# A change to a kernel

A Trainium2 kernel in raw Bass. Each change is traced through the code before it is run; then its result is given, and at the end why.

## The inputs

From the reference program:

~~~python
D_MODEL = 2048
BATCH = 1
SEQ = 512
DEPTH = 1
GRID_W = 64
CTX_LEN = 256
D_MIX = D_MODEL
D_FOURIER = D_MIX // 2
N_FOURIER_GROUPS = 4
FOURIER_GROUP = D_FOURIER // N_FOURIER_GROUPS
D_LRU = D_MIX - D_FOURIER
N_LRU_HEADS = 8
LRU_HEAD = D_LRU // N_LRU_HEADS
LRU_CONV = 4
LRU_C = 8.0
D_FF = 5632
FFN_CONV = 3
N_MOD = 6
EPS = 1e-6
POS_BASE = 10000.0
kernel_name = "hybrid_fourier_rglru_dit_block"
_drawn_inputs = setup_inputs
def setup_inputs(seed: int = 0) -> dict:
    key = jax.random.key(seed)
    ks = jax.random.split(key, 32)
    f32 = jnp.float32
    nrm = lambda k, shape, s: jax.random.normal(k, shape, f32) * s
    u = jax.random.uniform(ks[16], (DEPTH, 2, D_LRU), f32, 0.9, 0.999)
    a_base = u ** (1.0 / LRU_C)
    lam = jnp.log(a_base) - jnp.log1p(-a_base)
    return {
        "x": nrm(ks[0], (BATCH, SEQ, D_MODEL), 1.0),
        "c": nrm(ks[1], (BATCH, D_MODEL), 1.0),
        "ctx": nrm(ks[2], (BATCH, CTX_LEN, D_MODEL), 1.0),
        "c_ctx": nrm(ks[3], (D_MODEL,), 1.0),
        "w_ada": nrm(ks[4], (DEPTH, D_MODEL, N_MOD * D_MODEL), 0.5 * D_MODEL ** -0.5),
        "b_ada": nrm(ks[5], (DEPTH, N_MOD * D_MODEL), 0.01),
        "g_mix_pre": 1.0 + nrm(ks[6], (DEPTH, D_MODEL), 0.02),
        "g_mix_post": 1.0 + nrm(ks[7], (DEPTH, D_MODEL), 0.02),
        "g_ffn_pre": 1.0 + nrm(ks[8], (DEPTH, D_MODEL), 0.02),
        "g_ffn_post": 1.0 + nrm(ks[9], (DEPTH, D_MODEL), 0.02),
        "w_in": nrm(ks[10], (DEPTH, D_MODEL, D_FOURIER + 2 * D_LRU), D_MODEL ** -0.5),
        "conv_lru_w": nrm(ks[11], (DEPTH, LRU_CONV, D_LRU), LRU_CONV ** -0.5),
        "conv_lru_b": nrm(ks[12], (DEPTH, D_LRU), 0.01),
        "w_rec_gate": nrm(ks[13], (DEPTH, 2, N_LRU_HEADS, LRU_HEAD, LRU_HEAD), LRU_HEAD ** -0.5),
        "b_rec_gate": nrm(ks[14], (DEPTH, 2, D_LRU), 0.01),
        "w_in_gate": nrm(ks[15], (DEPTH, 2, N_LRU_HEADS, LRU_HEAD, LRU_HEAD), LRU_HEAD ** -0.5),
        "b_in_gate": nrm(ks[17], (DEPTH, 2, D_LRU), 0.01),
        "lru_lambda": lam,
        "w_fourier": nrm(ks[18], (DEPTH, N_FOURIER_GROUPS, FOURIER_GROUP, FOURIER_GROUP), FOURIER_GROUP ** -0.5),
        "b_fourier": nrm(ks[19], (DEPTH, D_FOURIER), 0.01),
        "w_out": nrm(ks[20], (DEPTH, D_MIX, D_MODEL), D_MIX ** -0.5),
        "w_up": nrm(ks[21], (DEPTH, D_MODEL, 2 * D_FF), D_MODEL ** -0.5),
        "conv_ffn_w": nrm(ks[22], (DEPTH, FFN_CONV, 2 * D_FF), FFN_CONV ** -0.5),
        "conv_ffn_b": nrm(ks[23], (DEPTH, 2 * D_FF), 0.01),
        "w_down": nrm(ks[24], (DEPTH, D_FF, D_MODEL), D_FF ** -0.5),
    }
def setup_inputs(seed=0):
    import zlib
    import numpy as np
    out = dict(_drawn_inputs(seed))
    spreads = {}
    factors = {'ctx': 5.817,
     'b_ada': 4.136,
     'g_mix_pre': 7.998,
     'g_mix_post': 8.0,
     'g_ffn_pre': 24.392,
     'g_ffn_post': 31.977,
     'conv_lru_b': 8.0,
     'b_rec_gate': 64.0,
     'b_in_gate': 64.0,
     'b_fourier': 64.0,
     'conv_ffn_b': 49.079}
    for name, (base, spread) in spreads.items():
        noise = np.random.default_rng([zlib.crc32(name.encode()), seed]).standard_normal(out[name].shape)
        drawn = base * np.exp(spread * noise) if base else spread * noise
        out[name] = __import__('jax').numpy.asarray(drawn.astype(out[name].dtype))
    for name, factor in factors.items():
        out[name] = (out[name] * factor).astype(out[name].dtype)
    return out
~~~

## The kernel

This version passes the check below. Parts that the changes do not touch are left out, as marked.

~~~python
from contextlib import ExitStack
import numpy as np
import concourse.bass as bass
from concourse import mybir
F32 = mybir.dt.float32
F32R = mybir.dt.float32r
ALU = mybir.AluOpType
ACT = mybir.ActivationFunctionType
ds = bass.ds
P = 128
D = 2048
KT = D // P
L = 512
C = 256
GRID = 64
HEADS = 8
GROUPS = 4
GW = 256
FT = 5632 // P
CH = 4
NCH = FT // CH
UNIT = 8 * P
NFREQ = L // 2 + 2
EPS = 1e-6
RING = 5
# ... lines 26 to 37 left out
UP, DOWN = {}, {}
# ... lines 39 to 41 left out
for _c in range(NCH):
    for _p in range(CH):
        if _c == 0 and _p < FIRST:
            continue
        UP[_c, _p] = _n
        _n += 4
        if _p == 0 and _c > 0:
            DOWN[_c - 1] = _n
# ... lines 50 to 55 stand in the diff
    COUNT[_n] = _n + 1 - sum(_d <= _n for _d in DOWN_TILE)
AFTER_OUT = {0: (), 1: (), 2: (OUT_H[4][1],), 3: OUT_H[5]}
for _m in range(4, KT):
    AFTER_OUT[_m] = (OUT_H[_m][0] + 4, OUT_H[_m][0] + 5)
AFTER_OUT[KT - 2] = (FFN0, FFN0 + 1, FFN0 + 2)
AFTER_OUT[KT - 1] = ()
# ... lines 62 to 66 left out
COLS = (0, 1, 2, 4, 3, 6, 7)
STRIPS = 5
EARLY = 8
# ... lines 70 to 90 left out
PAR = {}
NPAR = 0
for _name, _n in (("ones", P), ("ident", P), ("pick", 4), ("quarters", 4), ("cond", 2 * KT), ("b_ada", 6 * KT), ("g_mix_pre", KT), ("g_mix_post", KT),
# ... lines 94 to 97 left out
LATE = {}
# ... lines 99 to 104 left out
class Chain:
    def __init__(self, eng, sem):
        self.eng, self.sem, self.k = eng, sem, 0
    def step(self, ins):
        ins.then_inc(self.sem, 1)
        self.k += 1
    def wait(self):
        self.eng.wait_ge(self.sem, self.k)
def build(nc, x_t, ctx_t, par_d, late_d, stream, ada0, adabg, gates_d, tabs_d, wf_d, out_t):
    ctx = ExitStack()
    with ctx:
        def sem(name):
            return ctx.enter_context(nc.semaphore(name))
        def sbuf(stack, name, shape, dt=F32, side=None):
            return stack.enter_context(nc.sbuf_tensor(name, shape, dt, side=side))
        def twice(stack, raw, name, shape):
            with ExitStack() as s:
                first = sbuf(s, raw, shape)
# ... lines 123 to 129 left out
        eps = sbuf(ctx, "eps", [P, 1])
        decay = sbuf(ctx, "decay", [P, 3, 2 * HEADS])
        tot = sbuf(ctx, "tot", [P, 24])
        late_raw, h_hi = twice(ctx, "late_raw", "h_hi", [P, KT, L])
        x0, h_lo = twice(ctx, "x0", "h_lo", [P, KT, L])
        w_raw, w_lo = twice(ctx, "w_raw", "w_lo", [P, RING, UNIT])
        w_hi = sbuf(ctx, "w_hi", [P, RING, UNIT], F32R)
        def pcol(name, a=0, n=None):
            at, width = PAR[name]
            return par[:, ds(at + a, width if n is None else n)]
        def lcol(t, name, a=0, n=None):
            at, width = LATE[name]
            return t[:, ds(at + a, width if n is None else n)]
        def tile(t, k, a=0, b=L):
            return t[:, ds(k * L + a, b - a)]
        ones, ident, pick, quarters = pcol("ones"), pcol("ident"), pcol("pick"), pcol("quarters")
        gain_x, gain_c, gain_y, gain_f, gain_d = (gain[:, KT * i:KT * i + KT] for i in range(5))
# ... lines 147 to 193 left out
        x1 = sbuf(fin, "x1", [P, KT, L])
        acc = sbuf(fin, "acc", [P, KT * L])
# ... lines 196 to 203 left out
        mixer.close()
        with ExitStack() as s:
            cg = sbuf(s, "cg", [P, 2, L])
            cv = sbuf(s, "cv", [P, L])
            ss2 = sbuf(s, "ss2", [P, L])
# ... lines 209 to 214 stand in the diff
            if i < EARLY:
                return acc[:, ds((12 + 2 * (i % 2)) * L, 2 * L)]
            first = KT // 2 + 2 * ((i - EARLY) % 4)
            half_of = x0 if i < EARLY + 4 else late_raw
            return half_of[:, first:first + 2, :].rearrange("p k l -> p (k l)")
        def ada_acc(n):
            return (ada_acc1 if n == 3 else ada_acc0)[:, :]
        bank = [ctx.enter_context(nc.psum_tensor(f"bank{i}", [P, 512], F32)) for i in range(8)]
# ... lines 223 to 228 stand in the diff
        hi_done, lo_done, unit_used, down_done = sem("hi_done"), sem("lo_done"), sem("unit_used"), sem("down_done")
        a0_used, rows_copied, turned, mod_made = sem("a0_used"), sem("rows_copied"), sem("turned"), sem("mod_made")
        ada_eaten, ada_summed, ada_read = sem("ada_eaten"), sem("ada_summed"), sem("ada_read")
        act_chain, dve_chain = sem("act_chain"), sem("dve_chain")
        csig_done, csil_done, exp_lam, decay_done = sem("csig_done"), sem("csil_done"), sem("exp_lam"), sem("decay_done")
        x_posed, sq_done, sq_added = sem("x_posed"), sem("sq_done"), sem("sq_added")
# ... lines 235 to 239 left out
        xz_added, diag_made, spread = sem("xz_added"), sem("diag_made"), sem("spread")
# ... lines 241 to 243 left out
        totals, std_done, rms_done = sem("totals"), sem("std_done"), sem("rms_done")
# ... lines 245 to 255 left out
        m_done, m_rounded, m_split = sem("m_done"), sem("m_rounded"), sem("m_split")
        nyq_done, nyq_read = sem("nyq_done"), sem("nyq_read")
        p_done, p_rounded, p_split = sem("p_done"), sem("p_rounded"), sem("p_split")
        yf_done, yf_read = sem("yf_done"), sem("yf_read")
        yc_rounded, yc_ready, y_copied = sem("yc_rounded"), sem("yc_ready"), sem("y_copied")
        h2_pre, h2_rounded, h2_ready = (sem(n) for n in ("h2_pre", "h2_rounded", "h2_ready"))
# ... lines 262 to 267 stand in the diff
            return unit_used, COUNT[n]
        def positions(x, tables, k, n):
            piece = x[:, k:k + n, :].rearrange("p k (r c) -> p k r c", c=GRID)
            if k < KT // 2:
                rows = L // GRID
                pos = lcol(tables, "row_pos", rows * k, rows * n).rearrange("p (k r o) -> p k r o", k=n, o=1)
            else:
                pos = lcol(tables, "col_pos", GRID * (k - KT // 2), GRID * n).rearrange("p (k o c) -> p k o c", k=n, o=1)
            return piece, piece, pos.broadcast_to([P, n, L // GRID, GRID])
# ... lines 277 to 279 left out
        UG_BANK = [1, 6, 1, 1, 1, 1, 1, 1]
        UF_BANK = [0, 1, 3, 2, 4, 0, 1, 3]
        M_BANK, P_BANK, Y_BANK = (6, 7), (5, 2), ((5, 2), (6, 7))
        OUT_BANK = (0, 1, 3, 4)
        def UP_BANK(n):
            return ((0, 1), (3, 4), (2, 7), (5, 6))[n] if n < CH else (2 * (n % 2), 2 * (n % 2) + 1)
# ... lines 286 to 294 stand in the diff
                sp.dma_start(ada0_raw[:, u % A0SLOTS, :], ada0[u]).then_inc(a0_in[u % A0SLOTS], 16)
            sp.dma_start(par[:, :], par_d).then_inc(par_in, 16)
            sp.dma_start(pos0[:, :], late_d[:, 0:NPOS]).then_inc(pos_in, 16)
            for i in range(4):
                sp.dma_start(x0[:, 4 * i:4 * i + 4, :], x_t[:, 4 * i:4 * i + 4, :]).then_inc(x_in[i], 16)
            for i in range(2):
                sp.dma_start(c0[:, 8 * i:8 * i + 8, :], ctx_t[:, 8 * i:8 * i + 8, :]).then_inc(c_in[i], 16)
# ... lines 302 to 307 left out
            for h in range(HEADS):
                if h > 0:
                    sp.wait_ge(gates_done, 2 * h)
                sp.dma_start(g_raw[:, :], gates_d[h]).then_inc(gate_in, 16)
                for n in range(SLOT0 + 4 * h + 4, SLOT0 + 4 * h + 8):
                    load_unit(n)
            def load_strip(i):
                if i >= EARLY:
                    if i == EARLY:
                        sp.wait_ge(*used(OUT_H[KT - 1][1]))
                    sp.dma_start(strip_raw(i), adabg[STRIPS * KT + i]).then_inc(strip_late[i - EARLY], 16)
                else:
                    if i > 1:
                        sp.wait_ge(strip_used, i - 1)
                    sp.dma_start(strip_raw(i), adabg[STRIPS * KT + i]).then_inc(strip_in[i % 2], 16)
            for n in range(SLOT0 + 4 * HEADS + 4, UNITS):
                load_unit(n)
                if n in STRIPS_AT:
                    if n == OUT_H[4][1]:
# ... lines 327 to 336 stand in the diff
                for q in range(first, stop):
                    slot, _, before = ADA_RING[q]
                    if before >= 0:
                        pool.wait_ge(ada_eaten, before + 1)
                    if q == FFN_ADA * KT:
# ... lines 342 to 349 left out
            pool.wait_ge(*used(UX[7][1]))
# ... lines 351 to 365 left out
            for i in range(4):
                pool.dma_start(x1[:, 4 * i:4 * i + 4, :], x_t[:, 4 * i:4 * i + 4, :]).then_inc(x1_in[i], 16)
                load_ada(ADA_LOAD[i], ADA_LOAD[i + 1])
            load_ada(ADA_LOAD[4], len(COLS) * KT)
        @block.scalar
        def _(act):
            chain = Chain(act, act_chain)
# ... lines 373 to 380 stand in the diff
                a.activation(dst, src, ACT.Square).then_inc(sq_done, 1)
            def std(b, rms):
                a.activation(rms, b[:, 0:rms.shape[-1]], ACT.Sqrt, bias=eps[:, :], scale=1.0 / D).then_inc(std_done, 1)
            act.wait_ge(par_in, 16)
            a.activation(csil[:, :], pcol("cond"), ACT.Sigmoid).then_inc(csig_done, 1)
            chain.step(a.activation(decay[:, 0, :], pcol("lam"), ACT.Abs))
            chain.wait()
            a.activation(decay[:, 1, :], decay[:, 0, :], ACT.Exp, scale=-1.0).then_inc(exp_lam, 1)
# ... lines 389 to 394 left out
            for k in range(KT):
                act.wait_ge(x_posed, k // 4 + 1)
                square(sq0[:, k % 2, :], x0[:, k, :], k)
# ... lines 398 to 403 left out
            act.wait_ge(sq_added, KT)
            std(bank[0], ss_x[:, :])
            a.activation(sq0[:, 0, :], bank[0][:, :], ACT.Copy).then_inc(x_total, 1)
            act.wait_ge(totals0, 2)
            std(bank[1], ss_c[:, :])
            def copy_rows(c):
# ... lines 410 to 412 left out
                a.activation(ada_rows[:, :], bank[5][:, 0:2 * P], ACT.Copy).then_inc(rows_copied, 1)
            def round_h(c):
                for k in range(2 * c, 2 * c + 2):
                    act.wait_ge(h_pre, 2 * k + 1)
                    a.activation(h_hi[:, k, :], x0[:, k, :], ACT.Identity, bias=mod_x[:, k:k + 1]).then_inc(h_rounded, 1)
                    act.wait_ge(h_pre, 2 * k + 2)
                    a.activation(hc_hi[:, k, :], c0[:, k, :], ACT.Identity, bias=mod_c[:, k:k + 1]).then_inc(h_rounded, 1)
            hi(0)
            for c in range(NADA):
                copy_rows(c)
                round_h(c)
                hi(c + 1)
            def gelu(h):
                if h < 2:
                    act.wait_ge(first_ug, h + 1)
                else:
                    act.wait_ge(*used(UG[h][1]))
                a.activation(tile(y_lru, h), bank[UG_BANK[h]][:, :], ACT.Gelu_apprx_tanh).then_inc(gelu_done, 1)
            def seeds(h):
                taps, bias = pcol("lru_conv_w", h * 4 + 2, 1), pcol("lru_conv_b", h, 1)
                act.wait_ge(*used(UX[h][1]))
# ... lines 434 to 436 left out
                a.activation(xc[:, h % 2, C:C + L], bx[:, :], ACT.Identity, bias=bias, scale=taps).then_inc(xc_seed, 1)
                a.activation(xc[:, h % 2, 0:C], bc[:, 0:C], ACT.Identity, bias=bias, scale=taps).then_inc(xc_seed, 1)
            def sigmoids(h, d):
# ... lines 440 to 446 left out
                a.activation(lru_i[:, d, 0:C], bank[7][:, C:2 * C], ACT.Sigmoid, bias=bi).then_inc(gates_read, 1)
            def exps(h):
                chain.wait()
# ... lines 450 to 454 left out
                for d in range(2):
                    a.activation(lru_r[:, d, :], lru_r[:, d, :], ACT.Exp,
                                 scale=decay[:, 2, 2 * h + d:2 * h + d + 1]).then_inc(exp_done, 1)
            def roots(h):
                for d in range(2):
                    act.wait_ge(gap_done, 2 * h + d + 1)
                    a.activation(lru_u[:, d, :], lru_u[:, d, :], ACT.Sqrt).then_inc(root_done, 1)
            def copy_uf(n):
                act.wait_ge(*used(UF[n] + 1))
                a.activation(tile(y_four, n), bank[UF_BANK[n]][:, :], ACT.Copy).then_inc(uf_copied, 1)
            def round_wf(g):
# ... lines 466 to 468 left out
                a.activation(wf_hi[:, :, :], wf_raw[:, :, :], ACT.Copy).then_inc(wf_hi_done, 1)
# ... lines 470 to 474 left out
            for h in range(HEADS):
# ... lines 476 to 479 left out
                a.activation(xc_hi[:, :], xc[:, h % 2, :], ACT.Copy).then_inc(xc_round, 1)
# ... lines 481 to 484 left out
                a.activation(g_hi[:, :], g_raw[:, :], ACT.Copy).then_inc(gate_hi, 1)
# ... lines 486 to 495 left out
                if h == 7:
                    act.wait_ge(chan_in, 32)
                    a.activation(chan_hi[:, :, :], chan_raw[:, :, :], ACT.Copy).then_inc(chan_hi_done, 1)
# ... lines 499 to 505 left out
            def round_eo(n):
# ... lines 507 to 510 left out
                a.activation(eo_hi[:, n % 2, :, :], eo[:, :, :], ACT.Copy).then_inc(eo_rounded, 1)
            def round_m(g):
# ... lines 513 to 515 left out
                for t in range(2):
                    a.activation(m_hi[:, t, :], bank[M_BANK[t]][:, :], ACT.Copy).then_inc(m_rounded, 1)
            def round_p(g):
# ... lines 519 to 521 left out
                for t in range(2):
                    a.activation(p_hi[:, t, :], bank[P_BANK[t]][:, :], ACT.Copy).then_inc(p_rounded, 1)
            def round_yc(n):
# ... lines 525 to 527 left out
                a.activation(h_hi[:, n, :], src, ACT.Copy).then_inc(yc_rounded, 1)
# ... lines 529 to 542 left out
            a.activation(tok_hi[:, :, :], tok_raw[:, :, :], ACT.Copy).then_inc(tok_hi_done, 1)
# ... lines 544 to 552 left out
            act.wait_ge(*used(UF[7] + 1))
# ... lines 554 to 581 left out
            def out_tile(m):
                act.wait_ge(*used(OUT_H[m][1]))
                b = bank[OUT_BANK[m % 4]]
                if m == KT - 1:
                    a.activation(tile(acc, m), b[:, :], ACT.Copy).then_inc(y_copied, 1)
                square(sq1[:, 0, :], b[:, :], KT + 2 * m)
                if m > 0:
                    act.wait_ge(sq_added, KT + 2 * m)
                a.activation(sq1[:, 1, :], b[:, :], ACT.Square, scale=gain_y[:, m:m + 1]).then_inc(sq_done, 1)
                if m < KT - 1:
                    a.activation(tile(acc, m), b[:, :], ACT.Copy).then_inc(y_copied, 1)
# ... lines 593 to 598 left out
            a.activation(tot[:, 4:8], bank[7][:, 0:4], ACT.Sqrt, bias=eps[:, :], scale=1.0 / D).then_inc(std_done, 1)
            act.wait_ge(x1_total, 1)
            a.activation(tot[:, 12:16], tot[:, 8:12], ACT.Sqrt, bias=eps[:, :], scale=1.0 / D).then_inc(std_done, 1)
            act.wait_ge(late_in, 16)
            for k in range(KT):
                shift = mod_x[:, 3 * KT + k:3 * KT + k + 1]
                act.wait_ge(h2_pre, k + 1)
                a.activation(h_hi[:, k, :], tile(acc, k), ACT.Identity, bias=shift).then_inc(h2_rounded, 1)
                if k == 1:
                    act.wait_ge(strip_used, KT)
                    a.activation(ada_acc1[:, 0:2 * P], bank[2][:, 0:2 * P], ACT.Copy).then_inc(strip_copied, 1)
                hi(*AFTER_H2.get(k, ()))
            def seed(src, dst, at, done):
                a.activation(dst, src, ACT.Identity, bias=lcol(late_par, "ffn_conv_b", at, 1),
                             scale=lcol(late_par, "ffn_conv_w", at * 3 + 1, 1)).then_inc(done, 1)
            def round_act(q):
                a.activation(act_hi[:, q, :], cg[:, q % 2, :], ACT.Copy).then_inc(ffn_round, 1)
            def pair(c, p):
                n = c * CH + p
                b = UP_BANK(n)
                if n < FIRST:
                    u = FFN0 + 3 * FIRST + n
                    act.wait_ge(*used(u))
                    hi(*range(u + 3, u + 4 + (n == FIRST - 1)))
                else:
                    u = UP[c, p]
                    act.wait_ge(*used(u + 1))
                    hi(u + 4, u + 5)
                if n > 0:
                    act.wait_ge(ffn_prod, n)
                    if p > 0 and c > 0:
                        act.wait_ge(down_done, c * KT)
                    round_act((p - 1) % CH)
                if n > 1:
                    act.wait_ge(ffn_split, n - 1)
                seed(bank[b[0]][:, :], cg[:, p % 2, :], n, seed_g)
                if n >= FIRST:
                    act.wait_ge(*used(u + 3))
                    hi(u + 6, u + 7)
                seed(bank[b[1]][:, :], cv[:, :], n + FT, seed_v)
                act.wait_ge(conv_g, n + 1)
                a.activation(cg[:, p % 2, :], cg[:, p % 2, :], ACT.Gelu_apprx_tanh).then_inc(ffn_gelu, 1)
            for c in range(NCH):
                for p in range(CH):
                    pair(c, p)
                    if p == 0 and c > 0:
# ... lines 645 to 662 stand in the diff
            def three(out, w, w_l, v, v_l, start, stop):
                t.matmul(out, w, v, start=start, stop=False)
# ... lines 665 to 671 stand in the diff
                mm = t.matmul(bank[0][:, :], ones, sq0[:, k % 2, :], start=k == 0, stop=k == KT - 1)
                mm.then_inc(sq_added, 1)
            def ada_unit(u):
                i, slot = u % A0UNITS, u % A0SLOTS
                pe.wait_ge(a0_in[slot], 16 * (u // A0SLOTS) + 16)
# ... lines 677 to 693 left out
            for j in range(4):
                mm = t.matmul(bank[3][:, j:j + 1], sq0[:, 0, P * j:P * j + P], ident[:, 0:1], start=True, stop=True)
            mm.then_inc(totals0, 1)
            pe.wait_ge(csq_added, KT)
            t.matmul(bank[1][:, 0:C], ones, ss_c[:, :], start=True, stop=True).then_inc(totals0, 1)
            for u in range(4, A0UNITS):
                ada_unit(u)
            pe.wait_ge(std_done, 2)
            pe.wait_ge(x_kept, 1)
            def gates_of_two(k):
                for h in range(2):
                    mm = three(bank[UG_BANK[h]][:, :], *block_of(k // 2, 2 * h + k % 2), h_hi[:, k, :], h_lo[:, k, :],
# ... lines 706 to 708 left out
            def inputs_of_two(k):
                for h in range(2):
                    bx, bc = ux_bank(h)
                    w, w_l = block_of(k // 2, 4 + 2 * h + k % 2)
                    three(bx[:, :], w, w_l, h_hi[:, k, :], h_lo[:, k, :], k == 0, k == KT - 1)
                    mm = three(bc[:, 0:C], w, w_l, hc_hi[:, k, :], hc_lo[:, k, :], k == 0, k == KT - 1)
                if k % 2:
                    mm.then_inc(unit_used, 1)
            for c in range(NADA):
# ... lines 718 to 729 left out
                pe.wait_ge(lo_done, c + 1)
# ... lines 731 to 740 left out
            def half(out, n, which):
                pe.wait_ge(lo_done, n + 1)
# ... lines 743 to 751 left out
            def project_x(h):
                bx, bc = ux_bank(h)
                pe.wait_ge(xc_done, h - 1)
                for which in range(2):
                    n = UX[h][which]
                    pe.wait_ge(lo_done, n + 1)
# ... lines 758 to 810 left out
            def weights_dft(g):
# ... lines 812 to 820 left out
                for i in range(2):
                    for cs in range(2):
                        for j in range(2):
                            at = slice(GW * j + P * i, GW * j + P * i + P)
# ... lines 825 to 827 left out
            def channel_mix(g):
# ... lines 829 to 842 left out
                for cs in range(2):
                    for nt in range(2):
                        for i in range(2):
                            at = slice(P * nt, P * nt + P)
# ... lines 847 to 849 left out
            def token_dft(g):
# ... lines 851 to 855 left out
                for dt in range(2):
                    for cs in range(2):
                        for nt in range(2):
                            at = slice(GW * nt + P * dt, GW * nt + P * dt + P)
# ... lines 860 to 863 left out
            def out_half(m):
                n = OUT_H[m][0]
                pe.wait_ge(lo_done, n + 1)
# ... lines 867 to 871 left out
            def out_rest(*ks):
                for k in ks:
                    pe.wait_ge(yc_ready, k + 1)
                for m in range(4):
                    n = OUT_H[m][1]
                    pe.wait_ge(lo_done, n + 1)
# ... lines 878 to 940 left out
            def spread_tokens(diag, b):
                t.matmul(b[:, :], ones, diag, start=True, stop=True).then_inc(spread, 1)
            last = KT + 2 * KT
            pe.wait_ge(sq_added, last - 2)
# ... lines 945 to 958 left out
            pe.wait_ge(diag_made, 1)
# ... lines 960 to 962 left out
            pe.wait_ge(diag_made, 2)
# ... lines 964 to 966 left out
            def first_pairs(kg, pairs):
                pe.wait_ge(lo_done, FFN0 + FIRST * kg + pairs[-1] + 1)
                for j in range(4):
                    k = 4 * kg + j
                    pe.wait_ge(h2_ready, k + 1)
                    for pair in pairs:
                        b = UP_BANK(pair)
                        for i in range(2):
                            mm = three(bank[b[i]][:, :], *block_of(FFN0 + FIRST * kg + pair, 4 * i + j), h_hi[:, k, :], h_lo[:, k, :],
# ... lines 976 to 986 left out
            def up_pair(c, p):
                n, u, b = c * CH + p, UP[c, p], UP_BANK(c * CH + p)
                if n >= CH:
                    pe.wait_ge(conv_v, n - 1)
                for i in range(2):
                    for which in range(2):
                        half(bank[b[i]][:, :], u + 2 * i + which, which)
            def down(c, first=0):
                if first == 0:
                    pe.wait_ge(ffn_split, c * CH + CH)
                for m in range(first, KT):
                    n = DOWN[c] + m // 2
                    if m % 2 == 0:
                        pe.wait_ge(lo_done, n + 1)
                    if c * KT + m >= 4:
                        pe.wait_ge(down_added, c * KT + m - 3)
                    for k in range(CH):
                        mm = three(bank[4 + m % 4][:, :], *block_of(n, CH * (m % 2) + k), act_hi[:, k, :], act_lo[:, k, :],
                                   k == 0, k == CH - 1)
                    mm.then_inc(down_done, 1)
            up_pair(0, 3)
            for c in range(1, NCH):
                for p in range(CH):
                    up_pair(c, p)
                    if p == 0:
                        if c == 4:
                            pe.wait_ge(ada_read, 6)
                        if c == 6:
                            pe.wait_ge(ada_read, 7)
                        down(c - 1)
                    if (c, p) in FFN_SUM:
# ... lines 1018 to 1037 stand in the diff
            v = nc.vector
# ... lines 1039 to 1046 stand in the diff
                    v.tensor_copy(ss, sq).then_inc(sq_added, 1)
                else:
                    dve.wait_ge(sq_added, n + fewer)
                    v.tensor_tensor(ss, ss, sq, ALU.add).then_inc(sq_added, 1)
            def inverse_rms(n, rms):
                dve.wait_ge(std_done, n + 1)
                v.reciprocal(rms, rms).then_inc(rms_done, 1)
                dve.wait_ge(rms_done, n + 1)
            eaten = 0
            def eat_ada(blocks):
                nonlocal eaten
                for _i in range(blocks):
# ... lines 1059 to 1062 left out
                    dst, scale = ada_acc(n), csil[:, 2 * k:2 * k + 1]
                    if k == 0:
                        if ADA_FREE[n]:
                            dve.wait_ge(ada_summed, ADA_FREE[n])
                        v.tensor_scalar(dst, ada_raw(s), scale, None, ALU.mult).then_inc(ada_eaten, 1)
                    else:
                        dve.wait_ge(ada_eaten, q)
                        v.scalar_tensor_tensor(dst, ada_raw(s), scale, dst, ALU.mult, ALU.add).then_inc(ada_eaten, 1)
                    eaten += 1
            def take_ada(n, b, col=0):
                dve.wait_ge(ada_summed, n + 1)
                at = 2 * KT + 8 * COLS[n]
                v.tensor_tensor(mod_x[:, at:at + 8], b[:, col:col + 8], pcol("b_ada", at, 8), ALU.add).then_inc(ada_read, 1)
# ... lines 1076 to 1079 left out
            v.memset(eps[:, :], EPS)
            dve.wait_ge(pos_in, 16)
            for k in range(0, KT, 4):
                dve.wait_ge(x_in[k // 4], 16)
                v.tensor_tensor(*positions(x0, pos0, k, 4), ALU.add).then_inc(x_posed, 1)
            for k in range(KT):
# ... lines 1086 to 1088 left out
                else:
                    dve.wait_ge(csq_added, k)
                    v.tensor_tensor(ss_c[:, :], ss_c[:, :], csq0[:, k % 2, :], ALU.add).then_inc(csq_added, 1)
            dve.wait_ge(totals0, 1)
            v.tensor_copy(tot[:, 0:4], bank[3][:, 0:4]).then_inc(x_kept, 1)
# ... lines 1094 to 1098 left out
            def modulate(c):
# ... lines 1100 to 1102 left out
                v.tensor_tensor(part(mod_c, c), both[:, :, :, 1], part(pcol("b_ada"), c), ALU.add).then_inc(mod_made, 1)
                chain.wait()
# ... lines 1105 to 1108 left out
                chain.wait()
                for k in range(2 * c, 2 * c + 3):
# ... lines 1111 to 1115 left out
                    if k > 2 * c:
# ... lines 1117 to 1120 left out
                        v.scalar_tensor_tensor(hc_lo[:, j, :], c0[:, j, :], mod_c[:, j:j + 1], hc_hi[:, j, :].bitcast(F32),
                                               ALU.add, ALU.subtract).then_inc(h_ready, 1)
# ... lines 1123 to 1127 left out
            chain.wait()
            chain.step(v.reciprocal(t2, t1))
            chain.wait()
            chain.step(v.tensor_tensor(t1, decay[:, 1, :], t2, ALU.mult))
            chain.wait()
            chain.step(v.tensor_tensor(t2, t1, t1, ALU.mult))
            chain.wait()
            chain.step(v.tensor_scalar(t3, t2, 1.0 / 17, None, ALU.mult))
            for odd in (15, 13, 11, 9, 7, 5, 3):
                chain.wait()
                chain.step(v.scalar_tensor_tensor(t3, t3, 1.0 / odd, t2, ALU.add, ALU.mult))
            chain.wait()
            chain.step(v.scalar_tensor_tensor(t1, t3, 1.0, t1, ALU.add, ALU.mult))
            chain.step(v.tensor_scalar(t2, pcol("lam"), -1.0, 0.0, ALU.mult, ALU.max))
            chain.wait()
            chain.step(v.scalar_tensor_tensor(t3, t1, 2.0, t2, ALU.mult, ALU.add))
            chain.wait()
            chain.step(v.tensor_scalar(decay[:, 1, :], t3, 4.0, None, ALU.mult))
            v.tensor_scalar(decay[:, 2, :], t3, -8.0, None, ALU.mult).then_inc(decay_done, 1)
            def convolve(h):
                bx, bc = ux_bank(h)
                dve.wait_ge(xc_seed, 2 * h + 2)
                for tap, off in ((0, -2), (1, -1), (3, 1)):
                    w = pcol("lru_conv_w", h * 4 + tap, 1)
                    for b, at, n in ((bx, C, L), (bc, 0, C)):
                        first, last = max(0, -off), min(n, n - off)
                        dst = xc[:, h % 2, at + first:at + last]
                        if tap:
                            chain.wait()
                        ins = v.scalar_tensor_tensor(dst, b[:, first + off:last + off], w, dst, ALU.mult, ALU.add)
                        if tap == 3 and at == 0:
                            ins.then_inc(xc_done, 1)
# ... lines 1160 to 1164 left out
            def gap(h):
                for d in range(2):
                    dve.wait_ge(exp_done, h * 2 + d + 1)
                    chain.step(v.scalar_tensor_tensor(lru_u[:, d, :], lru_r[:, d, :], 1.0, lru_u[:, d, :], ALU.add, ALU.mult))
                    chain.wait()
                    chain.step(v.tensor_scalar(lru_r[:, d, :], lru_u[:, d, :], -1.0, 1.0, ALU.mult, ALU.add))
                    chain.wait()
                    v.scalar_tensor_tensor(lru_u[:, d, :], lru_r[:, d, :], 1.0, lru_u[:, d, :],
                                           ALU.add, ALU.mult).then_inc(gap_done, 1)
            def finish_head(h):
                for d in range(2):
# ... lines 1176 to 1178 left out
                    chain.wait()
                    if d == 0:
                        ins = v.tensor_tensor_scan(lru_u[:, d, :], lru_r[:, d, :], lru_i[:, d, :], 0.0, ALU.mult, ALU.add)
                    else:
                        a, b, o = (t[:, d, C - 1::-1] for t in (lru_r, lru_i, lru_u))
                        chain.step(v.tensor_tensor_scan(o, a, b, 0.0, ALU.mult, ALU.add))
                        chain.wait()
                        a, b, o = (t[:, d, C + L - 1:C - 1:-1] for t in (lru_r, lru_i, lru_u))
                        ins = v.tensor_tensor_scan(o, a, b, lru_u[:, d, 0:1], ALU.mult, ALU.add)
                    ins.then_inc(scan_done, 1)
                dve.wait_ge(scan_done, h * 2 + 2)
                chain.step(v.tensor_tensor(lru_u[:, 0, C:C + L], lru_u[:, 0, C:C + L], lru_u[:, 1, C:C + L], ALU.add))
                chain.wait()
                dve.wait_ge(gelu_done, h + 1)
                v.tensor_tensor(tile(y_lru, h), tile(y_lru, h), lru_u[:, 0, C:C + L], ALU.mult).then_inc(head_done, 1)
            def split_chan():
                dve.wait_ge(chan_hi_done, 1)
                v.tensor_tensor(chan_lo[:, :, :], chan_raw[:, :, :], chan_hi[:, :, :].bitcast(F32), ALU.subtract).then_inc(chan_lo_done, 1)
            def split_tok():
                dve.wait_ge(tok_hi_done, 1)
                v.tensor_tensor(tok_lo[:, :, :], tok_raw[:, :, :], tok_hi[:, :, :].bitcast(F32), ALU.subtract).then_inc(tok_lo_done, 1)
            def split_wf(g):
                dve.wait_ge(wf_hi_done, g + 1)
                v.tensor_tensor(wf_lo[:, :, :], wf_raw[:, :, :], wf_hi[:, :, :].bitcast(F32), ALU.subtract).then_inc(wf_lo_done, 1)
# ... lines 1203 to 1227 left out
            def read_nyq(g):
# ... lines 1229 to 1236 left out
                bias = pcol("b_fourier", g * 2, 2)
# ... lines 1238 to 1350 left out
            def place(i):
                dve.wait_ge(x1_in[i // 2], 16)
                v.tensor_tensor(*positions(x1, late_par, 2 * i, 2), ALU.add).then_inc(x_posed, 1)
            def cross(k):
# ... lines 1355 to 1359 left out
                else:
                    dve.wait_ge(xz_added, k)
                    chain.step(v.scalar_tensor_tensor(prod[:, :], tile(acc, k), gain_y[:, k:k + 1], x1[:, k, :], ALU.mult, ALU.mult))
                    chain.wait()
                    v.tensor_tensor(ss_xz[:, :], ss_xz[:, :], prod[:, :], ALU.add).then_inc(xz_added, 1)
# ... lines 1365 to 1390 left out
            def diagonal(dst, col):
                for j in range(4):
                    ins = v.tensor_scalar(dst[:, P * j:P * j + P], ident, tot[:, col + j:col + j + 1], None, ALU.mult)
                ins.then_inc(diag_made, 1)
# ... lines 1395 to 1400 left out
            chain.wait()
            chain.step(v.scalar_tensor_tensor(q, bank[6][:, 0:4], 2.0, q, ALU.mult, ALU.add))
            chain.wait()
            chain.step(v.tensor_tensor(q, q, r1, ALU.mult))
            chain.wait()
            v.tensor_tensor(q, q, tot[:, 0:4], ALU.add).then_inc(x1_total, 1)
            def residual(k):
                chain.step(v.scalar_tensor_tensor(tile(acc, k), tile(acc, k), gain_y[:, k:k + 1], bank[5][:, :], ALU.mult, ALU.mult))
                chain.wait()
# ... lines 1410 to 1412 left out
            dve.wait_ge(spread, 1)
            residual(0)
            dve.wait_ge(spread, 2)
            def take_strips():
                at = 2 * KT + 8 * STRIPS
# ... lines 1418 to 1420 left out
                bias = pcol("b_ada", at, 8).rearrange("p (q j) -> p q j", j=2)
                v.tensor_tensor(new, turned_cols, bias, ALU.add).then_inc(strip_read, 1)
# ... lines 1423 to 1425 left out
            for k in range(KT):
# ... lines 1427 to 1429 left out
                chain.wait()
# ... lines 1431 to 1435 left out
                v.scalar_tensor_tensor(h_lo[:, k, :], tile(acc, k), mod_x[:, 3 * KT + k:3 * KT + k + 1],
                                       h_hi[:, k, :].bitcast(F32), ALU.add, ALU.subtract).then_inc(h2_ready, 1)
                lo(*AFTER_H2.get(k, ()))
            def convolve_ffn(b, dst, at, done):
                chain.step(v.scalar_tensor_tensor(dst[:, 1:L], b[:, 0:L - 1], lcol(late_par, "ffn_conv_w", at * 3, 1), dst[:, 1:L],
                                                  ALU.mult, ALU.add))
                chain.wait()
                v.scalar_tensor_tensor(dst[:, 0:L - 1], b[:, 1:L], lcol(late_par, "ffn_conv_w", at * 3 + 2, 1), dst[:, 0:L - 1],
                                       ALU.mult, ALU.add).then_inc(done, 1)
            def split_act(n, q):
                dve.wait_ge(ffn_round, n + 1)
                v.tensor_tensor(act_lo[:, q, :], cg[:, q % 2, :], act_hi[:, q, :].bitcast(F32), ALU.subtract).then_inc(ffn_split, 1)
            def pair(c, p):
                n = c * CH + p
# ... lines 1450 to 1454 left out
                if n < FIRST:
                    u = FFN0 + 3 * FIRST + n
                    lo(*range(u + 3, u + 4 + (n == FIRST - 1)))
                else:
                    u = UP[c, p]
                    lo(u + 4, u + 5)
                if n > 0:
                    split_act(n - 1, (p - 1) % CH)
                dve.wait_ge(seed_g, n + 1)
                convolve_ffn(bank[b[0]], cg[:, p % 2, :], n, conv_g)
                if n in ADA_PAIRS:
                    eat_ada(1)
                if n >= FIRST:
                    lo(u + 6, u + 7)
                dve.wait_ge(seed_v, n + 1)
                convolve_ffn(bank[b[1]], cv[:, :], n + FT, conv_v)
                dve.wait_ge(conv_v, n + 1)
                dve.wait_ge(ffn_gelu, n + 1)
                v.tensor_tensor(cg[:, p % 2, :], cg[:, p % 2, :], cv[:, :], ALU.mult).then_inc(ffn_prod, 1)
            def add_down(c, m):
                dve.wait_ge(down_done, c * KT + m + 1)
                if c == 0:
                    v.tensor_copy(tile(acc, m), bank[4 + m % 4][:, :]).then_inc(down_added, 1)
                else:
                    v.tensor_tensor(tile(acc, m), tile(acc, m), bank[4 + m % 4][:, :], ALU.add).then_inc(down_added, 1)
            for c in range(NCH):
                for p in range(CH):
                    pair(c, p)
                    if p == 0 and c > 0:
                        for m in range(KT):
                            add_down(c - 1, m)
                            if m % 2:
                                lo(DOWN[c - 1] + m // 2 + 4)
# ... lines 1488 to 1506 stand in the diff
    scale = 1 / np.sqrt(L * GW)
    n, k = np.arange(L // 2)[:, None], np.arange(NFREQ)[None, :]
    turn_tok = 2 * np.pi * ((n * k) % L) / L
    sines = np.sin(turn_tok)
    sines[(2 * n * k) % L == 0] = 0.0
    out = np.zeros((4, P, 2 * NFREQ), np.float32)
    for t, table in enumerate((np.cos(turn) * scale, np.sin(turn) * scale, np.cos(turn_tok), sines)):
# ... lines 1514 to 1516 left out
def position_tables():
    quarter = D // 4
# ... lines 1519 to 1528 left out
def kernel(**inputs):
# ... lines 1530 to 1538 left out
    w_out = units16(np.concatenate([w["w_out"][D // 2:], w["w_out"][:D // 2]]))
    w_up = units16(w["w_up"])
    w_down = w["w_down"].reshape(NCH, CH, P, 8, 2, P).transpose(0, 3, 2, 4, 1, 5).reshape(NCH, 8, P, UNIT)
    stream = np.empty((UNITS, P, UNIT), np.float32)
    firsts = w_in[[16, 17, 8, 9]].reshape(4, 2, P, 4, 2, P)
    stream[0:8] = firsts.transpose(1, 3, 2, 0, 4, 5).reshape(8, P, UNIT)
    for h in range(2, HEADS):
        stream[UX[h][0]:UX[h][1] + 1], stream[UG[h][0]:UG[h][1] + 1] = w_in[8 + h], w_in[16 + h]
    for n in range(8):
        stream[UF[n]:UF[n] + 2] = w_in[n]
    for m in range(KT):
        stream[OUT_H[m][0]], stream[OUT_H[m][1]] = w_out[m]
# ... lines 1551 to 1591 left out
    out = nc.dram_tensor("out_t", (P, KT, L), F32, kind="ExternalOutput").ap()
# ... lines 1593 to 1596 left out
~~~

## The check

Each version is built for the chip and then run in the instruction-level simulator with its race detector on. The run must end, and the outputs must be finite and agree with the reference within bounds. A version can fail by a data race, a semaphore race, a deadlock, NaN or inf, wrong values, a read of memory that it has not written, or a refusal by the build. The simulator fills memory that was never written with NaN and refuses most reads of bytes that still belong to an earlier tile.

## Change 1, to the kernel above

~~~diff
--- before.py
+++ after.py
@@ -50,6 +50,8 @@
             _n += KT // 2
 DOWN[NCH - 1] = _n
 UNITS = _n + KT // 2
+KEPT = 3
+H = L // 2
 DOWN_TILE = {DOWN[_c] + _u: KT * _c + 2 * _u + 2 for _c in range(NCH) for _u in range(KT // 2)}
 COUNT = {}
 for _n in range(UNITS):
@@ -209,6 +211,21 @@
             act_hi = sbuf(s, "act_hi", [P, CH, L], F32R)
             act_lo = sbuf(s, "act_lo", [P, CH, L], F32R)
         fin.close()
+        def raw_unit(n):
+            if n < UNITS - KEPT:
+                return w_raw[:, n % RING, :]
+            i = n - UNITS + KEPT
+            return x0[:, 2 * i:2 * i + 2, :].rearrange("p k l -> p (k l)")
+        def hi_unit(n):
+            if n < UNITS - KEPT:
+                return w_hi[:, n % RING, :]
+            i = n - UNITS + KEPT
+            return h_hi[:, 2 * i:2 * i + 2, :].rearrange("p k l -> p (k l)")
+        def lo_unit(n):
+            if n < UNITS - KEPT:
+                return w_lo[:, n % RING, :]
+            i = n - UNITS + KEPT
+            return h_lo[:, 2 * i:2 * i + 2, :].rearrange("p k l -> p (k l)")
         def ada_raw(s):
             return ada_raw0[:, :] if s == 0 else ada_raw12[:, s - 1, :]
         def strip_raw(i):
@@ -223,6 +240,7 @@
         par_in, pos_in, late_in = sem("par_in"), sem("pos_in"), sem("late_in")
         x_in, c_in = [sem(f"x_in{i}") for i in range(4)], [sem(f"c_in{i}") for i in range(2)]
         x1_in = [sem(f"x1_in{i}") for i in range(4)]
+        kept_in = [sem(f"kept_in{i}") for i in range(KEPT)]
         raw_in = [sem(f"raw_in{i}") for i in range(RING)]
         a0_in = [sem(f"a0_in{i}") for i in range(A0SLOTS)]
         ada_in = [sem(f"ada_in{i}") for i in range(ASLOTS)]
@@ -262,6 +280,8 @@
         seed_g, seed_v, conv_g, conv_v = sem("seed_g"), sem("seed_v"), sem("conv_g"), sem("conv_v")
         ffn_gelu, ffn_prod, ffn_round, ffn_split = (sem(n) for n in ("ffn_gelu", "ffn_prod", "ffn_round", "ffn_split"))
         down_added, out_ready, stored = sem("down_added"), sem("out_ready"), sem("stored")
+        def raw_sem(n):
+            return (raw_in[n % RING], 16 * (n // RING) + 16) if n < UNITS - KEPT else (kept_in[n - UNITS + KEPT], 16)
         def used(n):
             if n in DOWN_TILE:
                 return down_done, DOWN_TILE[n]
@@ -286,9 +306,11 @@
         @block.sync
         def _(sp):
             def load_unit(n):
-                if n >= RING:
+                if n >= UNITS - KEPT:
+                    sp.wait_ge(*used(DOWN[NCH - 1] - 1))
+                elif n >= RING:
                     sp.wait_ge(*used(n - RING))
-                sp.dma_start(w_raw[:, n % RING, :], stream[n]).then_inc(raw_in[n % RING], 16)
+                sp.dma_start(raw_unit(n), stream[n]).then_inc(raw_sem(n)[0], 16)
             def load_a0(u):
                 if u >= A0SLOTS:
                     sp.wait_ge(a0_used, u - A0SLOTS + 1)
@@ -327,10 +349,11 @@
                         sp.wait_ge(yc_ready, KT)
                     for i in STRIPS_AT[n]:
                         load_strip(i)
-            for k in range(KT):
-                sp.wait_ge(out_ready, k + 1)
-                sp.dma_start(out_t[:, k, :], x1[:, k, :]).then_inc(stored, 16)
-            sp.wait_ge(stored, 16 * KT)
+            for i in range(2 * KT):
+                k, at = i % KT, i // KT * H
+                sp.wait_ge(out_ready, i + 1)
+                sp.dma_start(out_t[:, k, at:at + H], x1[:, k, at:at + H]).then_inc(stored, 16)
+            sp.wait_ge(stored, 16 * 2 * KT)
         @block.gpsimd
         def _(pool):
             def load_ada(first, stop):
@@ -373,8 +396,8 @@
             a = nc.scalar
             def hi(*units):
                 for n in units:
-                    act.wait_ge(raw_in[n % RING], 16 * (n // RING) + 16)
-                    a.activation(w_hi[:, n % RING, :], w_raw[:, n % RING, :], ACT.Copy).then_inc(hi_done, 1)
+                    act.wait_ge(*raw_sem(n))
+                    a.activation(hi_unit(n), raw_unit(n), ACT.Copy).then_inc(hi_done, 1)
             def square(dst, src, n, fewer=0):
                 if n > 1:
                     act.wait_ge(sq_added, n - 1 + fewer)
@@ -645,18 +668,21 @@
                         for n in range(DOWN[c - 1], DOWN[c - 1] + KT // 2):
                             act.wait_ge(*used(n))
                             hi(n + 4)
+            def tail_root(half):
+                act.wait_ge(totals, half + 1)
+                a.activation(tot[:, 2 * half:2 * half + 2], bank[half][:, 0:2], ACT.Sqrt, bias=eps[:, :], scale=1.0 / D).then_inc(std_done, 1)
             c = NCH - 1
             act.wait_ge(ffn_prod, FT)
             round_act(CH - 1)
             act.wait_ge(ffn_split, FT)
-            for n in range(DOWN[c], DOWN[c] + 4):
-                act.wait_ge(*used(n))
-                hi(n + 4)
-            for m in range(KT):
-                act.wait_ge(down_added, c * KT + m + 1)
-                square(cg[:, m % 2, :], tile(acc, m), m + 3 * KT, -2)
-            act.wait_ge(totals, 1)
-            std(bank[0], ss2[:, :])
+            hi(*range(DOWN[c] + 4, UNITS))
+            for i in range(2 * KT):
+                m, at = i % KT, i // KT * H
+                act.wait_ge(down_added, c * KT + i + 1)
+                square(cg[:, i % 2, 0:H], tile(acc, m, at, at + H), i + 3 * KT, -2)
+                if i == KT + 3:
+                    tail_root(0)
+            tail_root(1)
         @block.tensor
         def _(pe):
             t = nc.tensor
@@ -665,7 +691,7 @@
                 t.matmul(out, w, v_l, start=False, stop=False)
                 return t.matmul(out, w_l, v, start=False, stop=stop)
             def block_of(n, j):
-                return w_hi[:, n % RING, P * j:P * j + P], w_lo[:, n % RING, P * j:P * j + P]
+                return hi_unit(n)[:, P * j:P * j + P], lo_unit(n)[:, P * j:P * j + P]
             pe.wait_ge(csil_done, 2)
             for k in range(KT):
                 pe.wait_ge(sq_done, k + 1)
@@ -1018,20 +1044,41 @@
                         pe.wait_ge(down_added, c * KT)
                         sum_ada(FFN_SUM[c, p], bank[4])
             c = NCH - 1
+            def last_down(i, ks):
+                m, at = i % KT, i // KT * H
+                for k in ks:
+                    mm = three(bank[4 + m % 4][:, 0:H], *block_of(DOWN[c] + m // 2, CH * (m % 2) + k), act_hi[:, k, at:at + H],
+                               act_lo[:, k, at:at + H], k == 0, k == CH - 1)
+                if k == CH - 1:
+                    mm.then_inc(down_done, 1)
+            def tail_totals(half):
+                pe.wait_ge(sq_added, 3 * KT - 2 + KT * (half + 1))
+                for j in range(2):
+                    at = half * H + P * j
+                    mm = t.matmul(bank[half][:, j:j + 1], ss2[:, at:at + P], ones[:, 0:1], start=True, stop=True)
+                mm.then_inc(totals, 1)
+            def tail_spread(half):
+                pe.wait_ge(diag_made, 3 + half)
+                t.matmul(bank[2 + half][:, 0:H], ones, cv[:, half * H:half * H + H], start=True, stop=True).then_inc(spread, 1)
             pe.wait_ge(ffn_split, FT - 1)
-            for m in range(4):
-                n = DOWN[c] + m // 2
-                pe.wait_ge(lo_done, n + 1)
-                pe.wait_ge(down_added, c * KT + m - 3)
-                for k in range(CH - 1):
-                    three(bank[4 + m][:, :], *block_of(n, CH * (m % 2) + k), act_hi[:, k, :], act_lo[:, k, :], k == 0, False)
+            for i in range(4):
+                pe.wait_ge(lo_done, DOWN[c] + i // 2 + 1)
+                pe.wait_ge(down_added, c * KT + i - 3)
+                last_down(i, range(CH - 1))
             pe.wait_ge(ffn_split, FT)
-            for m in range(4):
-                three(bank[4 + m][:, :], *block_of(DOWN[c] + m // 2, CH * (m % 2) + CH - 1), act_hi[:, CH - 1, :], act_lo[:, CH - 1, :],
-                      False, True).then_inc(down_done, 1)
-            down(c, 4)
-            pe.wait_ge(sq_added, 4 * KT - 2)
-            t.matmul(bank[0][:, :], ones, ss2[:, :], start=True, stop=True).then_inc(totals, 1)
+            for i in range(4):
+                last_down(i, (CH - 1,))
+            for i in range(4, 2 * KT):
+                if i < KT:
+                    pe.wait_ge(lo_done, DOWN[c] + i // 2 + 1)
+                pe.wait_ge(down_added, c * KT + i - 3)
+                last_down(i, range(CH))
+                if i == KT + 2:
+                    tail_totals(0)
+                if i == KT + 5:
+                    tail_spread(0)
+            tail_totals(1)
+            tail_spread(1)
         @block.vector
         def _(dve):
             chain = Chain(dve, dve_chain)
@@ -1039,8 +1086,7 @@
             def lo(*units):
                 for n in units:
                     dve.wait_ge(hi_done, n + 1)
-                    s = n % RING
-                    v.tensor_tensor(w_lo[:, s, :], w_raw[:, s, :], w_hi[:, s, :].bitcast(F32), ALU.subtract).then_inc(lo_done, 1)
+                    v.tensor_tensor(lo_unit(n), raw_unit(n), hi_unit(n).bitcast(F32), ALU.subtract).then_inc(lo_done, 1)
             def add_square(ss, sq, n, first=False, fewer=0):
                 dve.wait_ge(sq_done, n + 1)
                 if first:
@@ -1488,19 +1534,47 @@
             assert eaten == len(COLS) * KT
             chain.step(v.tensor_tensor(gain_d, mod_x[:, 5 * KT:6 * KT], pcol("g_ffn_post"), ALU.mult))
             split_act(FT - 1, CH - 1)
-            for m in range(KT):
-                add_down(NCH - 1, m)
-                if m % 2 and m < 8:
-                    lo(DOWN[NCH - 1] + m // 2 + 4)
-                for j in range(2 * m - KT, 2 * m - KT + 2):
-                    if j >= 0:
-                        add_square(ss2[:, :], cg[:, j % 2, :], j + 3 * KT, first=(j == 0), fewer=-2)
-            inverse_rms(4, ss2[:, :])
-            chain.wait()
-            for k in range(KT):
-                chain.step(v.scalar_tensor_tensor(tile(acc, k), tile(acc, k), gain_d[:, k:k + 1], ss2[:, :], ALU.mult, ALU.mult))
-                chain.wait()
-                v.tensor_tensor(x1[:, k, :], x1[:, k, :], tile(acc, k), ALU.add).then_inc(out_ready, 1)
+            c = NCH - 1
+            lo(DOWN[c] + 4)
+            def add_last(i):
+                m, at = i % KT, i // KT * H
+                dve.wait_ge(down_done, c * KT + i + 1)
+                piece = tile(acc, m, at, at + H)
+                v.tensor_tensor(piece, piece, bank[4 + m % 4][:, 0:H], ALU.add).then_inc(down_added, 1)
+            def last_square(i):
+                at = i // KT * H
+                add_square(ss2[:, at:at + H], cg[:, i % 2, 0:H], i + 3 * KT, first=(i % KT == 0), fewer=-2)
+            def tail_factor(half):
+                rms = tot[:, 2 * half:2 * half + 2]
+                inverse_rms(4 + half, rms)
+                for j in range(2):
+                    at = half * H + P * j
+                    ins = v.tensor_scalar(cv[:, at:at + P], ident, tot[:, 2 * half + j:2 * half + j + 1], None, ALU.mult)
+                ins.then_inc(diag_made, 1)
+            def store(half, ks):
+                at = half * H
+                dve.wait_ge(spread, 3 + half)
+                for k in ks:
+                    piece = tile(acc, k, at, at + H)
+                    chain.step(v.scalar_tensor_tensor(piece, piece, gain_d[:, k:k + 1], bank[2 + half][:, 0:H], ALU.mult, ALU.mult))
+                    chain.wait()
+                    v.tensor_tensor(x1[:, k, at:at + H], x1[:, k, at:at + H], piece, ALU.add).then_inc(out_ready, 1)
+            for i in range(2 * KT):
+                add_last(i)
+                if i > 0:
+                    last_square(i - 1)
+                if i < KEPT:
+                    lo(DOWN[c] + 5 + i)
+                if i == KT + 4:
+                    tail_factor(0)
+                    chain.wait()
+                if i > KT + 5:
+                    store(0, (i - KT - 6,))
+            last_square(2 * KT - 1)
+            store(0, range(10, 12))
+            tail_factor(1)
+            store(0, range(12, KT))
+            store(1, range(KT))
 def dft_tables():
     j, c = np.arange(GW)[:, None], np.arange(GW)[None, :]
     turn = 2 * np.pi * ((j * c) % GW) / GW
~~~

### Trace

**Step 1, the diff in order.**
- Constants `KEPT = 3`, `H = 256`.
- `raw_unit`, `hi_unit`, `lo_unit`: the last three stream units move from the ring to chunks 0..5 of `x0`, `h_hi`, `h_lo`.
- Semaphores `kept_in[0..2]`, and `raw_sem`.
- `load_unit`: kept units wait for `used(DOWN[NCH-1]-1)`.
- Output DMAs: 32 halves of `x1`, `stored` to 512.
- `hi`, `lo`, `block_of` use the new accessors.
- ACT tail: `hi` of four units at once, 32 half squares, `tail_root` writing `tot[:, 0:4]` from banks 0 and 1.
- PE tail: 32 half tiles in banks 4..7, totals in banks 0/1, spreads in banks 2/3 from `cv`.
- DVE tail: `add_last`, `last_square`, `tail_factor`, `store`, interleaved.

**Step 2, which units move.** `UNITS = DOWN[10] + 8`. Call `DOWN[10]` N. Units N..N+4 stay in the ring, and N+5, N+6, N+7 are kept with i = 0, 1, 2. `x0[:, 2*i:2*i+2, :]` merges to [128, 1024], equal to `UNIT`. Every second-half tile rereads the weights, so all eight units must survive to the end. Five ring units fill exactly five slots and three live outside, so nothing overwrites them. The body of `twice` is partly left out. Its use for `w_raw`/`w_lo` and for `x0`/`h_lo` is the same pairing, and `x0`, `h_lo` are filled in turn, so an in-place subtract at equal offsets matches the ring's form whether the names share bytes or not. `h_hi` is paired with `late_raw`, whose late strips sit in chunks 8..15 and were consumed before `h2`.

**Step 3, are `h_hi` and `h_lo` free when the kept units arrive?** The last readers are the matmuls of `up_pair(10, 3)`, units N-4..N-1. N-1 is not a down unit, so `used(N-1)` is `unit_used, COUNT[N-1]`, raised after the last up matmul. PE matmuls complete in program order, as the Trainium skill's TensorE page says, so all earlier reads are covered. The DMA follows that wait. `hi` waits for `kept_in[i]` at 16, so its write to `h_hi` is behind it too, and `lo` waits for `hi_done`. One DMA uses each `kept_in`, so no increment can be mistaken for another.

**Step 4, unit N+4 in the ring.** The removed `act.wait_ge(*used(n))` also guarded `w_hi`. The slot of N+4 was that of N-1. `load_unit(N+4)` takes the `elif` and waits `used(N-1)`; ACT waits for that DMA. The overwrite of `w_hi` is ordered through it. The last pair converts N..N+3 (`u = N-4`, `u+4..u+7`), then come N+4..N+7, so `hi_done` keeps its count. On DVE, `lo(N+4)` precedes the loop and i = 0, 1, 2 do N+5, N+6, N+7; `lo_done` follows in order.

**Step 5, half tiles.** c*KT = 160. For i = 0..3, `range(CH - 1)` does k = 0..2 with start at k = 0 and no stop; after the loop k = 2, no increment. The second pass does k = 3, stops, and increments. The four open groups lie in different banks. At i = 0 PE waits `down_added` 157, the add of tile 12 of chunk 9, the last user of bank 4. At i = 16 it waits 173, the add of i = 12, again bank 4. At i = 31 it waits 188, the add of i = 27, bank 7. `add_last(i)` waits `down_done` 161+i. The outdated `DOWN_TILE` entries of this chunk have no waiter: the largest `n - RING` is N-1.

**Step 6, squares.** ACT square i has n = 48+i and waits `sq_added` 45+i. Before the tail the count is 46 (`last - 2`), and `last_square(j)` leaves 47+j, so 45+i means square i-2 has been consumed, the user of the same `cg` slot. The first trips write `cg` after `ffn_split` FT. `add_square` at n = 49 waits 47; n = 64 is `first` and copies into the second half of `ss2`; n = 65 waits 63, its copy's count. The last gives 78. `tail_totals` waits 46+16 = 62 and 78, both exact.

**Step 7, totals and factor.** The matmul has `ss2[:, at:at+P]` stationary and a column of ones moving: output partition p is the total of token at+p, in column j. The second `start=True` clears bits, not data, and nothing accumulates, so column 0 stands. Banks 0 and 1 last held pair 42, read before the squares. `tail_root` takes `totals` 1 and 2; the removed wait for 1 shows no earlier increments. `std_done` was 4, so waits for 5 and 6 fit, and `rms_done` likewise. `tot[:, 2*half:...]` holds the root; the `rms_done` wait precedes its use as pointer scalar, which the VectorE page's warning about same-engine reads requires. The diagonals go to `cv`, last read by the product of pair 43, which `ffn_prod` and `ffn_round` put before `split_act`.

**Step 8, spreading.** `diag_made` waits are 3 and 4 after the earlier 1 and 2, and `spread` likewise. Ones times the diagonal gives 1/rms per token on all partitions. Banks 2 and 3 last held pair 43, read before `conv_v`. The `store` product has only one PSUM tensor input, which is legal for VectorE. PE writes bank 3 while DVE may read bank 2; no bank is shared.

**Step 9, can the interleaving lock?** PE after i = 18 needs `sq_added` 62, from DVE trip 16, which needs only tile 16. PE after i = 21 needs `diag_made` 3, from DVE trip 20, which needs tile 20, `last_square(19)` and `std_done` 5. ACT gives that after square 19, which needs `add_last(19)` and `last_square(17)`, both before. Total 0 was issued after tile 18. DVE trip 22 needs tile 22, issued after the spread, and then `store(0, (0,))`. At the end `last_square(31)` precedes `tail_factor(1)`, whose chain is PE total, ACT root, DVE diagonal, PE spread. No cycle appears.

**Step 10, stores.** Trips 22..31 store k = 0..9, then 10..11, 12..15, then half 1. `out_ready` i+1 thus matches k = i % 16 and `at`. Does `store` damage `acc` still to be squared? It touches only first-half columns, whose squares are all in total 0. `gain_d` is covered by `chain.wait()` at trip 20; each product is waited for before the residual add.

**Step 11, weighing.** Three semaphores are added; the full count is not printed, but the space growth is nil. The riskiest new access is the DMA into `x0` chunks 0..5 over live `h_lo`, closed by `sp.wait_ge(*used(DOWN[NCH - 1] - 1))`. Next is the PE wait for the diagonal in mid-stream, which step 9 closes. No fault was found, so the forecast is a pass.

Verdict before the run: it passes the check (chance of passing: 90 in 100).

### Result

The version passed the check.

## Why change 1 passed

A near version failed with a semaphore race:

~~~text
SemaphoreRace: SP (I-893) increments semaphore 114:raw_in1 from 1088 to 1104 and is not ordered after Activation (I-3068)'s wait for it >= 1088, which can be met by SP (I-883) (incremented it to 1088) and also by this update: on hardware the wait may pass after either.
~~~

From that version to this one:

~~~diff
--- before.py
+++ after.py
@@ -241,4 +241,5 @@
         x_in, c_in = [sem(f"x_in{i}") for i in range(4)], [sem(f"c_in{i}") for i in range(2)]
         x1_in = [sem(f"x1_in{i}") for i in range(4)]
+        kept_in = [sem(f"kept_in{i}") for i in range(KEPT)]
         raw_in = [sem(f"raw_in{i}") for i in range(RING)]
         a0_in = [sem(f"a0_in{i}") for i in range(A0SLOTS)]
@@ -280,4 +281,6 @@
         ffn_gelu, ffn_prod, ffn_round, ffn_split = (sem(n) for n in ("ffn_gelu", "ffn_prod", "ffn_round", "ffn_split"))
         down_added, out_ready, stored = sem("down_added"), sem("out_ready"), sem("stored")
+        def raw_sem(n):
+            return (raw_in[n % RING], 16 * (n // RING) + 16) if n < UNITS - KEPT else (kept_in[n - UNITS + KEPT], 16)
         def used(n):
             if n in DOWN_TILE:
@@ -308,5 +311,5 @@
                 elif n >= RING:
                     sp.wait_ge(*used(n - RING))
-                sp.dma_start(raw_unit(n), stream[n]).then_inc(raw_in[n % RING], 16)
+                sp.dma_start(raw_unit(n), stream[n]).then_inc(raw_sem(n)[0], 16)
             def load_a0(u):
                 if u >= A0SLOTS:
@@ -394,5 +397,5 @@
             def hi(*units):
                 for n in units:
-                    act.wait_ge(raw_in[n % RING], 16 * (n // RING) + 16)
+                    act.wait_ge(*raw_sem(n))
                     a.activation(hi_unit(n), raw_unit(n), ACT.Copy).then_inc(hi_done, 1)
             def square(dst, src, n, fewer=0):
~~~

The easiest place to break was the completion semaphore of the kept loads. In the ring, a load of unit n first waits for `used(n - RING)`. That use needs the earlier unit converted, so ACT's wait on the same `raw_in` entry has already passed. Kept units wait only for `used(DOWN[NCH - 1] - 1)`, the end of the last up pair. That says nothing of ACT's waits for the first down units: ACT reaches them in its own queue, and the last up matmuls do not need them.

The near version still had `.then_inc(raw_in[n % RING], 16)` for the kept loads. In `raw_in1` the value 1088 is 16 * 68, which is unit 336, and 1104 belongs to unit 341, five later. The next increment was thus not ordered after ACT's wait for 1088, as the message says, and nothing ordered it after the landing of the load that made 1088 either. The rule comes from the message. The Trainium skill's DMA page gives the chip side: two DMAs in flight on one semaphore can fill each other's count before the first has landed.

Here `raw_sem` gives each kept unit its own `kept_in[n - UNITS + KEPT]` at 16, and both `sp.dma_start(raw_unit(n), stream[n]).then_inc(raw_sem(n)[0], 16)` and `act.wait_ge(*raw_sem(n))` use it. Each is incremented by one DMA, so its wait has one meaning. Behaviour on a chip: not run.

The trace in hindsight. The forecast was right. Step 3 decided it: "One DMA uses each `kept_in`, so no increment can be mistaken for another." It did not say that the kept loads' wait leaves both the landing of unit n - 5 and ACT's wait for it unordered, which is the danger the near run shows. Recounted: `sq_added` 62 and 78, `down_added` 157, 173 and 188, and stores k = 0..9 in trips 22..31 all agree. Step 2 rested on the partly unprinted `twice` and step 11 on an unprinted semaphore total; the pass settles both for the build and the simulator, not for the chip.

To carry over. When some loads leave a ring and get an earlier or different wait, check that their completion semaphore is not still shared with a ring load when the new wait covers neither that load's landing nor its consumer's wait.
